# A change to a kernel

A Trainium2 kernel in raw Bass. Each change is traced through the code before it is run; then its result is given, and at the end why.

## The inputs

From the reference program:

~~~python
D_MODEL = 1024
BATCH = 1
SEQ = 128
DEPTH = 2
DEC_BATCH = 1
DEC_SEQ = 128
PAST_LEN = 128
GRID_W = 64
N_LAYERS_A = (DEPTH + 1) // 2
N_LAYERS_B = DEPTH // 2
A_HEADS = 8
A_DQK = 128
A_DV = 256
A_QK = A_HEADS * A_DQK
A_VW = A_HEADS * A_DV
A_IN_COLS = 2 * A_QK + 2 * A_VW + 4 * A_HEADS
A_CONV = 5
A_CHUNK = 64
B_CONV = 31
D_FF = 3584
N_EXPERTS = 8
TOP_K = 2
EPS = 1e-6
POS_THETA = 10000.0
kernel_name = 'hybrid_mlstm_conformer_diffusion_step'
_drawn_inputs = setup_inputs
def setup_inputs(seed: int = 0) -> dict:
    key = jax.random.key(seed)
    ks = jax.random.split(key, 32)
    nrm = lambda k, shape, s: jax.random.normal(k, shape, jnp.float32) * s
    gain = lambda k, shape: 1.0 + nrm(k, shape, 0.02)
    D = D_MODEL
    return {
        'x_prompt': nrm(ks[0], (BATCH, SEQ, D), 1.0),
        'x_sample': nrm(ks[1], (DEC_BATCH, DEC_SEQ, D), 1.0),
        'state_C': nrm(ks[2], (DEC_BATCH, N_LAYERS_A, 2, A_HEADS, A_DQK, A_DV), 0.5),
        'state_n': nrm(ks[3], (DEC_BATCH, N_LAYERS_A, 2, A_HEADS, A_DQK), 0.5),
        'state_m': nrm(ks[4], (DEC_BATCH, N_LAYERS_A, 2, A_HEADS), 1.0),
        'c': nrm(ks[5], (DEC_BATCH, D), 1.0),
        'c_ctx': nrm(ks[6], (D,), 1.0),
        'w_ada': nrm(ks[7], (DEPTH, D, 6 * D), 0.5 * D ** -0.5),
        'b_ada': nrm(ks[8], (DEPTH, 6 * D), 0.02),
        'norm_mix': gain(ks[9], (DEPTH, D)),
        'norm_ffn': gain(ks[10], (DEPTH, D)),
        'a_w_in': nrm(ks[11], (N_LAYERS_A, D, A_IN_COLS), D ** -0.5),
        'a_w_conv': nrm(ks[12], (N_LAYERS_A, A_CONV, 2 * A_QK), A_CONV ** -0.5),
        'a_b_gate': jnp.array([0.0, 3.0, 0.0, 3.0], jnp.float32)[None, :, None]
                    + nrm(ks[13], (N_LAYERS_A, 4, A_HEADS), 0.1),
        'a_gn': gain(ks[14], (N_LAYERS_A, A_VW)),
        'a_w_out': nrm(ks[15], (N_LAYERS_A, A_VW, D), A_VW ** -0.5),
        'b_w_pw1': nrm(ks[16], (N_LAYERS_B, D, 2 * D), D ** -0.5),
        'b_w_dw': nrm(ks[17], (N_LAYERS_B, B_CONV, D), B_CONV ** -0.5),
        'b_b_dw': nrm(ks[18], (N_LAYERS_B, D), 0.02),
        'b_norm': gain(ks[19], (N_LAYERS_B, D)),
        'b_w_pw2': nrm(ks[20], (N_LAYERS_B, D, D), D ** -0.5),
        'ff_w1': nrm(ks[21], (N_LAYERS_A, D, 2 * D_FF), D ** -0.5),
        'ff_w2': nrm(ks[22], (N_LAYERS_A, D_FF, D), D_FF ** -0.5),
        'moe_router': nrm(ks[23], (N_LAYERS_B, D, N_EXPERTS), D ** -0.5),
        'moe_w1': nrm(ks[24], (N_LAYERS_B, N_EXPERTS, D, 2 * D_FF), D ** -0.5),
        'moe_w2': nrm(ks[25], (N_LAYERS_B, N_EXPERTS, D_FF, D), D_FF ** -0.5),
        'norm_out': gain(ks[26], (D,)),
    }
def setup_inputs(seed=0):
    import zlib
    import numpy as np
    out = dict(_drawn_inputs(seed))
    spreads = {}
    factors = {'state_C': 4.525,
     'state_n': 8.0,
     'state_m': 6.698,
     'norm_ffn': 4.118,
     'a_gn': 6.973,
     'b_b_dw': 8.0,
     'b_norm': 6.695,
     'norm_out': 2.791}
    for name, (base, spread) in spreads.items():
        noise = np.random.default_rng([zlib.crc32(name.encode()), seed]).standard_normal(out[name].shape)
        drawn = base * np.exp(spread * noise) if base else spread * noise
        out[name] = __import__('jax').numpy.asarray(drawn.astype(out[name].dtype))
    for name, factor in factors.items():
        out[name] = (out[name] * factor).astype(out[name].dtype)
    return out
~~~

## The kernel

This version passes the check below. Parts that the changes do not touch are left out, as marked.

~~~python
import numpy as np
import concourse.bass as bass
from concourse import mybir
from contextlib import ExitStack
P = 128
D = 1024
KD = D // P
G = 2
T = G * P
HEADS = 8
DV = 256
DVA = DV + 1
DIR = 2
FF = 3584
FC = FF // P
EXPERTS = 8
# ... lines 17 to 20 left out
ROWS = 32 * (DIR - 1) + HEADS
BIG = 1e30
SLOTS = 7
STAGE = 3072
MIX = 2048
ADA_TILES = 4
# ... lines 27 to 67 left out
ST_MOE = ST_PW2 + N_PW2
ROW = 512
GROUPS = FF // ROW
GC = ROW // P
PER = STAGE // ROW
EXPERT_ROWS = []
# ... lines 74 to 82 left out
GATHER_ROW = 156
CUT = 3
CUTS = len(EXPERT_ROWS) // CUT
W_BUFS = 4
FF_CUTS = 2 * FC
FRONT = CUT * ROW // P
def behind(row):
    return min(row // CUT + W_BUFS, CUTS)
# ... lines 91 to 103 left out
C_DESC = C_MASK + DIR * P
C_EPS = C_DESC + G * EXPERTS
C_TRI = C_EPS + 1
C_IOTA = C_TRI + P
# ... lines 108 to 114 stand in the diff
    ALU = mybir.AluOpType
    ACT = mybir.ActivationFunctionType
    X = mybir.AxisListType.X
    ctx = ExitStack()
    with ctx:
        def sb(name, *shape):
            return ctx.enter_context(nc.sbuf_tensor(name, list(shape), f32))
        def sem(name):
            return ctx.enter_context(nc.semaphore(name))
        ring = sb("ring", P, SLOTS, STAGE)
        x = sb("x", P, G, D)
        xn = sb("xn", P, G, D)
        hT = sb("hT", P, KD, T)
        gate_b = sb("gate_b", P, G * D)
        so = sb("so", P, 2 * HEADS, T)
        vec = sb("vec", P, V_ALL)
        cst = sb("cst", P, C_ALL)
        rc = sb("rc", ROWS, 4)
        wg = so[:, :, :].rearrange("p c t -> p (c t)")[:, 0:KD * 2 * ROWS].rearrange("p (k w r) -> p k w r", k=KD, w=2)
        wr = sb("wr", P, KD, EXPERTS)
        silu_c = sb("silu_c", P, KD, 32)
        ce = sb("ce", P, KD * G)
        cd = sb("cd", P, KD * G)
        mod = sb("mod", P, 12, KD, G)
        scl = sb("scl", P, 4, KD, G)
        ss = sb("ss", P, G)
        rstd = sb("rstd", P, G)
        mean = sb("mean", P, G)
        half = sb("half", P, G)
# ... lines 144 to 154 stand in the diff
            n = int(np.prod(shape))
            a = work[0:rows, at[0]:at[0] + n]
            at[0] += n
            assert at[0] <= WORK
            if len(shape) == 1:
                return a
            names = "abcd"[:len(shape)]
            return a.rearrange(f"p ({' '.join(names)}) -> p {' '.join(names)}",
                               **{k: v for k, v in zip(names, shape)})
# ... lines 164 to 167 left out
        row = carve(8, P, rows=ROWS)
        nat = carve(8, P, rows=ROWS)
        col = carve(6, ROWS)
# ... lines 171 to 206 left out
        xi = carve(D)
        y_sb = carve(D)
# ... lines 209 to 213 left out
        sel = carve(G, EXPERTS)
        place = carve(G, EXPERTS)
        spill = carve(G, EXPERTS)
# ... lines 217 to 222 stand in the diff
        gain_out = work[:, 0:D]
        th = carve(ROW)
        sg = carve(ROW)
        hid_tok = carve(ROW)
        more = OVER + 1
# ... lines 228 to 233 stand in the diff
        ones = cst[:, C_ONE:C_ONE + P]
        mask = cst[:, C_MASK:C_MASK + DIR * P].rearrange("p (d t) -> p d t", d=DIR)
        desc = cst[:, C_DESC:C_DESC + G * EXPERTS].rearrange("p (g e) -> p g e", g=G)
        eps = cst[:, C_EPS:C_EPS + 1]
        tri = cst[:, C_TRI:C_TRI + P]
        iota = cst[:, C_IOTA:C_IOTA + P]
        htok = xn
        first.close()
        def part(name, *shape):
            return ctx.enter_context(nc.sbuf_tensor(name, list(shape), f32r))
        w_hi, w_lo = part("w_hi", P, W_BUFS, CUT * ROW), part("w_lo", P, W_BUFS, CUT * ROW)
        hg = part("hg", P, 2, KD, P)
        hg_hi, hg_lo = hg[:, 0, :, :], hg[:, 1, :, :]
        hid = part("hid", P, 4, ROW)
        hid_hi, hid_lo = hid[:, 0:2, :], hid[:, 2:4, :]
        hT_hi = hg[:, :, :, :].rearrange("p a k t -> p (a k t)").rearrange("p (k t) -> p k t", t=T)
        hT_lo = [hid[:, 2:4, :].rearrange("p a (k t) -> p (a k) t", t=T), part("hT_lo", P, KD // 2, T)[:, :, :]]
        og_hi, og_lo = (a.rearrange(n).rearrange("p (s c t) -> p s c t", s=4, c=2)
                        for a, n in ((hg[:, :, :, :], "p a k t -> p (a k t)"), (hid[:, :, :], "p a n -> p (a n)")))
# ... lines 253 to 258 stand in the diff
        no_in = sem("no_in")
        loaded = [sem(f"loaded{i}") for i in range(SLOTS)]
        stage_used = sem("stage_used")
# ... lines 262 to 285 left out
        u_done, e_done, act_done = sem("u_done"), sem("e_done"), sem("act_done")
# ... lines 287 to 292 left out
        sel_ready, pos_psum, plan_ready = sem("sel_ready"), sem("pos_psum"), sem("plan_ready")
        htok_psum, htok_ready0, htok_ready1 = sem("htok_psum"), sem("htok_ready0"), sem("htok_ready1")
        gathered, hg_hi_ready, hg_ready, y_ready = sem("gathered"), sem("hg_hi_ready"), sem("hg_ready"), sem("y_ready")
# ... lines 296 to 301 stand in the diff
        hid_turned, hid_hi_ready, hid_ready = sem("hid_turned"), sem("hid_hi_ready"), sem("hid_ready")
        block = ctx.enter_context(nc.Block())
        def slot(n):
            return n % SLOTS
# ... lines 306 to 317 left out
        def _(sp):
            def load(src, base, count, width, first=0):
                def one(n, row, j):
                    sp.wait_ge(stage_used, n - SLOTS + 1)
                    sp.dma_start(ring[:, slot(base + j), 0:width],
                                 src[bass.ds(row, 1), :, :].rearrange("o p n -> (o p) n")
                                 ).then_inc(loaded[slot(base + j)], 16)
                turns = count // SLOTS
                if turns > 1:
                    with sp.Fori(0, turns) as i:
                        for j in range(SLOTS):
                            one(i * SLOTS + (base + j), i * SLOTS + (first + j), j)
                else:
                    turns = 0
                for j in range(turns * SLOTS, count):
                    one(base + j, first + j, j)
            sp.dma_start(vec[:, :], vecs).then_inc(vec_in, 16)
            for n in range(SLOTS):
                if n == 2:
                    sp.dma_start(x[:, :, :], x_in).then_inc(x_in_s, 16)
                    sp.dma_start(gate[:, 1, :], pos).then_inc(pos_in, 16)
                    sp.dma_start(cst[:, :], consts).then_inc(cst_in, 16)
                sp.dma_start(ring[:, n, 0:MIX], mix[n]).then_inc(loaded[n], 16)
            load(mix, SLOTS, ST_FF - SLOTS, MIX, SLOTS)
            load(ff, ST_FF, FC, STAGE)
            load(mix, ST_PW1, ST_MOE - ST_PW1, MIX, ST_FF)
            def expert_stage(m, row, j):
                sp.dma_start(ring[:, slot(ST_MOE + j), :], moe[bass.ds(row, 1), :, :].rearrange("o p n -> (o p) n")
                             ).then_inc(loaded[slot(ST_MOE + j)], 16)
# ... lines 347 to 365 stand in the diff
            pool.memset(half[:, :], -0.5)
            pool.memset(silu_c[:, :, :], 0.0).then_inc(silu_zero, 1)
            pool.memset(vaug[:, :, :, DV:DVA], 1.0).then_inc(memsets, 1)
# ... lines 369 to 376 left out
            def norm_root(q):
                pool.wait_ge(ss_ready, q + 1)
                pool.wait_ge(ss1_ready, q + 1)
                pool.tensor_scalar(mean[:, :], ss[:, :], EPS, None, ALU.add).then_inc(mean_ready, 1)
                roots[0] += 1
                pool.wait_ge(mean_ready, roots[0])
                pool.tensor_tensor(rstd[:, :], mean[:, :], half[:, :], ALU.pow).then_inc(rstd_ready, 1)
# ... lines 384 to 387 left out
            for it in range(ITS):
                h, g = it // 2, it % 2
                pool.wait_ge(hs_squared, it + 1)
                pool.tensor_scalar(mean[:, 0:1], small[:, 4:5], EPS, None, ALU.add).then_inc(mean_ready, 1)
                roots[0] += 1
                pool.wait_ge(mean_ready, roots[0])
                pool.tensor_tensor(small[:, 6:7], mean[:, 0:1], half[:, 0:1], ALU.pow).then_inc(hs_root, 1)
                if g == 1 and h + 2 < HEADS:
                    pool.wait_ge(num_done, it + 1)
                    state_in(h + 2)
# ... lines 398 to 404 stand in the diff
            pool.memset(pad31, 0.0).then_inc(memsets, 1)
            norm_root(2)
            norm_root(3)
            pool.wait_ge(xg_zeroed, 16 * ZEROED)
# ... lines 409 to 411 left out
            for j in range(2):
                for g in range(G):
                    n = j * G + g
                    pool.indirect_dma_start(xg[:, :], bass.IndirectOffsetOnAxis(ap=dest[:, n:n + 1], axis=0),
                                            htok[:, g, :], None).then_inc(xg_stored, 16)
# ... lines 417 to 427 stand in the diff
                for j in range(2):
                    n = 2 * G + j * G + g
                    pool.indirect_dma_start(picked[:, j, g, :], None, yg[:, :],
                                            bass.IndirectOffsetOnAxis(ap=dest[:, n:n + 1], axis=0)
# ... lines 432 to 434 left out
        def _(act):
            n_chain = [0]
            def link(ins):
                n_chain[0] += 1
                ins.then_inc(act_chain, 1)
                act.wait_ge(act_chain, n_chain[0])
            act.wait_ge(vec_in, 16)
            act.activation(ce[:, :], vec[:, V_COND:V_COND + KD * G], ACT.Exp, scale=-1.0).then_inc(cond_exp, 1)
# ... lines 443 to 451 left out
            def norm_turn(q):
                square_sum(q)
                act.activation(xn[:, 0, :], x[:, 0, :], ACT.Copy, scale=rstd[:, 0:1]).then_inc(xn0_ready, 1)
                turn_out(q)
            def turn_out(q):
                for b in range(2):
# ... lines 458 to 460 left out
                    for i in range(4):
                        k = 4 * b + i
                        act.activation(hT[:, k, 0:P], ps[:, YB + b, i * P:(i + 1) * P], ACT.Identity,
                                       scale=scl[:, q, k, 0:1], bias=mod[:, 3 * q, k, 0:1]).then_inc(hT0_ready, 1)
            def gate_copies(q):
                for i in range(4):
# ... lines 467 to 469 left out
                    act.activation(gate[:, i // 2, (i % 2) * 512:(i % 2 + 1) * 512], ps[:, i, :],
                                   ACT.Copy).then_inc(gateb_ready, 1)
            def ada_evict(w, stage):
                act.wait_ge(stage_used, stage + 1)
                if w >= 1:
                    act.wait_ge(ada_turned, w)
                act.activation(ada_rows, ps[:, MODB, :], ACT.Copy).then_inc(ada_out, 1)
            act.wait_ge(cst_in, 16)
            square_sum(0)
            act.activation(xn[:, 0, :], x[:, 0, :], ACT.Copy, scale=rstd[:, 0:1]).then_inc(xn0_ready, 1)
# ... lines 480 to 482 left out
            act.activation(gate_tok, ps[:, UB + 1, 0:G * 2 * ROWS], ACT.Copy).then_inc(gates_out, 1)
            def qk_out(h):
                act.wait_ge(stage_used, IN_STAGE[3 * h] + 1)
# ... lines 486 to 502 left out
            def qk_tanh(h):
# ... lines 504 to 506 left out
                act.activation(eq[:, h % 2, :, :], ca[:, h % 2, :, :], ACT.Tanh, scale=0.5).then_inc(qk_exp, 1)
            def v_out(h):
                act.wait_ge(stage_used, IN_STAGE[3 * h + 1] + 1)
                act.activation(vaug[:, h % 2, :, 0:DV], ps[:, MISC, :].rearrange("p (g v) -> p g v", g=G), ACT.Copy
                               ).then_inc(proj_out, 1)
            def o_out(h):
                act.wait_ge(stage_used, IN_STAGE[3 * h + 2] + 1)
                act.activation(so[:, 2 * h:2 * h + 2, :], ps[:, MISC, :].rearrange("p (c t) -> p c t", c=2), ACT.Tanh,
                               scale=0.5).then_inc(proj_out, 1)
# ... lines 516 to 536 left out
            act.activation(row[:, 2:4, :], rt[:, 4, :, :], ACT.Exp, scale=-1.0).then_inc(gate_exps, 1)
            act.activation(row[:, 4, :], row[:, 7, :], ACT.Exp, scale=-1.0, bias=rc[:, 2:3]).then_inc(gate_exps, 1)
# ... lines 539 to 541 left out
            for h in range(HEADS):
# ... lines 543 to 547 left out
                act.activation(stc[:, h % 2, :, :], ps[:, QB:QB + 2, 0:DVA], ACT.Copy).then_inc(qc_used, 1)
# ... lines 549 to 571 left out
            act.wait_ge(xg_zeroed, 16 * ZEROED)
# ... lines 573 to 575 left out
            for s in range(N_OUT):
                n = ST_OUT + s
                if s >= 4:
                    act.wait_ge(stage_used, ST_OUT + s - 3)
                act.activation(og_hi[:, s % 4, :, :], so[:, 2 * s:2 * s + 2, :], ACT.Copy).then_inc(og_hi_ready, 1)
                act.wait_ge(loaded[slot(n)], 16 * (n // SLOTS + 1))
                for j in range(2):
                    b = (2 * s + j) % W_BUFS
                    if s >= 2:
                        if j == 0:
                            act.wait_ge(out_used, s - 1)
                        else:
                            act.wait_ge(stage_used, ST_OUT + s - 1)
                    act.activation(w_hi[:, b, 0:D], ring[:, slot(n), j * D:(j + 1) * D], ACT.Copy).then_inc(out_hi, 1)
                if s == 3:
                    gate_copies(0)
            def ff_high(c, j):
                n = ST_FF + c
                act.wait_ge(loaded[slot(n)], 16 * (n // SLOTS + 1))
                if c >= 2:
                    if j == 0:
                        act.wait_ge(front_used, c - 1)
                    else:
                        act.wait_ge(stage_used, ST_FF + c - 1)
                act.activation(w_hi[:, (2 * c + j) % W_BUFS, :], ring[:, slot(n), j * CUT * ROW:(j + 1) * CUT * ROW],
                               ACT.Copy).then_inc(hi_ready, 1)
            act.wait_ge(out_used, N_OUT - 1)
            ff_high(0, 0)
            act.wait_ge(stage_used, ST_OUT + N_OUT - 1)
            ff_high(0, 1)
            norm_turn(1)
            for b in range(2):
# ... lines 608 to 610 left out
                act.activation(hT_hi[:, ks, :], hT[:, ks, :], ACT.Copy).then_inc(hT_hi_ready, 1)
# ... lines 612 to 631 left out
            for s in range(N_PW1):
                act.wait_ge(stage_used, pw1_stage(s) + 1)
                act.activation(fe[:, s % 2, :], ps[:, UB + s % 2, T:2 * T], ACT.Tanh, scale=0.5).then_inc(glu_exp, 1)
# ... lines 635 to 649 left out
            act.activation(rb, rb, ACT.Exp, scale=-0.5).then_inc(rb_ready, 1)
            for k in range(KD):
                act.wait_ge(z_ready, k + 1)
                act.activation(ez[:, k, :], z[:, k, :], ACT.Tanh, scale=0.5).then_inc(ez_ready, 1)
# ... lines 654 to 658 left out
            for b in range(2):
                act.wait_ge(htok_psum, b + 1)
                act.activation(htok[:, 0, b * 512:(b + 1) * 512], ps[:, YB + b, :], ACT.Copy).then_inc(htok_ready0, 1)
            def hg_high(i):
                act.wait_ge(gathered, i + 1)
                act.activation(hg_hi, ps[:, UB:UB + 2, :].rearrange("p b (k t) -> p (b k) t", k=4), ACT.Copy
                               ).then_inc(hg_hi_ready, 1)
            def last_output(i):
                act.wait_ge(stage_used, i * CUTS + ST_MOE)
                act.activation(y_sb.rearrange("p (b n) -> p b n", b=2), ps[:, YB:YB + 2, :], ACT.Copy
                               ).then_inc(y_ready, 1)
                act.wait_ge(y_ready, i + 1)
# ... lines 671 to 680 stand in the diff
                    for q in range(GROUPS):
# ... lines 682 to 691 stand in the diff
                        if s % 2 == 0:
                            act.wait_ge(loaded[sl], i * (16 * FC // SLOTS) + 16 * ((ST_MOE + s // 2) // SLOTS + 1))
# ... lines 694 to 701 stand in the diff
            act.wait_ge(fin_ready, 1)
            act.dma_start(y_out[:, 1, :], xn[:, 1, :]).then_inc(y_stored, 16)
            act.wait_ge(fin_ready, 2)
            act.dma_start(y_out[:, 0, :], xn[:, 0, :]).then_inc(y_stored, 16)
# ... lines 706 to 710 left out
        def _(dve):
            n_chain = [0]
            def link(ins):
                n_chain[0] = n_chain[0] + 1
                ins.then_inc(dve_chain, 1)
                dve.wait_ge(dve_chain, n_chain[0])
            STT, TT, TS = dve.scalar_tensor_tensor, dve.tensor_tensor, dve.tensor_scalar
            dve.wait_ge(cond_exp, 1)
            link(TS(cd[:, :], ce[:, :], 1.0, None, ALU.add))
# ... lines 720 to 725 left out
            TT(x[:, 1, :], x[:, 1, :], gate[:, 1, :], ALU.add).then_inc(x_ready, 1)
            def modulation(w):
# ... lines 728 to 737 left out
                else:
# ... lines 739 to 741 left out
                    STT(scl[:, q, :, :], mod[:, v, :, :], 1.0, vec[:, gain:gain + KD].unsqueeze(2).to_broadcast([P, KD, G]),
                        ALU.add, ALU.mult).then_inc(mod_ready, 1)
            def square_sum(q):
                dve.tensor_tensor_reduce(out=xn[:, 1, :], in0=x[:, 1, :], in1=x[:, 1, :], scale=1.0 / D, scalar=0.0,
                                         op0=ALU.mult, op1=ALU.add, accum_out=ss[:, 1:2]).then_inc(ss1_ready, 1)
                dve.wait_ge(rstd_ready, q + 1)
            def norm(q):
                dve.wait_ge(x_ready, q + 1)
                square_sum(q)
                TS(xn[:, 1, :], x[:, 1, :], rstd[:, 1:2], None, ALU.mult).then_inc(xn1_ready, 1)
            def norm_turn(q):
                if q > 0:
                    norm(q)
                for b in range(2):
# ... lines 756 to 758 left out
                    for i in range(4):
                        k = 4 * b + i
                        TS(hT[:, k, P:T], ps[:, YB + 2 + b, i * P:(i + 1) * P], scl[:, q, k, 1:2], mod[:, 3 * q, k, 1:2],
                           ALU.mult, ALU.add).then_inc(hT1_ready, 1)
# ... lines 763 to 769 left out
            STT(rt[:, 4, :, :], rt[:, 3, :, :], -1.0, rt[:, 3, :, :], ALU.mult, ALU.min).then_inc(gate_abs, 1)
# ... lines 771 to 794 left out
            TT(rt[:, 4, :, :], rt[:, 3, :, :], row[:, 6:8, :], ALU.add).then_inc(gate_M, 1)
# ... lines 796 to 804 left out
            def gate_columns():
# ... lines 806 to 809 left out
                TS(kscale[:, 0, :], kscale[:, 0, :], Q_SCALE, None, ALU.mult).then_inc(cols_ready, 1)
# ... lines 811 to 814 left out
            def masked(it):
                dve.wait_ge(front, it + 1)
                TT(tmp[:, it % 2, :, :], ps[:, UB + it % 2, P:3 * P].rearrange("p (d t) -> p d t", d=DIR), mask,
                   ALU.add).then_inc(tmp_ready, 1)
# ... lines 819 to 845 left out
            def head_sum(it):
# ... lines 847 to 862 left out
                STT(hs, src[:, 1, 0:DV], small[:, 15:16], h0, ALU.mult, ALU.add).then_inc(num_used, 1)
            def head_normed(it):
# ... lines 865 to 867 left out
                TS(hn, hs, small[:, 6:7], None, ALU.mult).then_inc(hn_ready, 1)
# ... lines 869 to 906 left out
            def residual(q, last_stage, scale=1.0):
                dve.wait_ge(stage_used, last_stage)
# ... lines 909 to 913 left out
                TT(x[:, :, :], x[:, :, :], gate, ALU.add).then_inc(x_ready, 1)
            def ff_low(c, j):
                n = 2 * c + j
                dve.wait_ge(hi_ready, n + 1)
                TT(w_lo[:, n % W_BUFS, :], ring[:, slot(ST_FF + c), j * CUT * ROW:(j + 1) * CUT * ROW],
                   w_hi[:, n % W_BUFS, :].bitcast(f32), ALU.subtract).then_inc(split_ready, 1)
# ... lines 920 to 933 left out
            for b in range(2):
                ks = slice(4 * b, 4 * b + 4)
                dve.wait_ge(hT_hi_ready, b + 1)
                TT(hT_lo[b], hT[:, ks, :], hT_hi[:, ks, :].bitcast(f32), ALU.subtract).then_inc(hT_lo_ready, 1)
            for c in range(FC):
                for j in range(2):
                    if c + 1 < FC:
                        ff_low(c + 1, j)
                    if j == 0:
                        dve.wait_ge(e_done, c + 1)
                        up = ps[:, UB + c % 2, T:2 * T]
# ... lines 945 to 947 left out
                        TT(ff_lo[:, c % 2, :], fact[:, c % 2, :], ff_hi[:, c % 2, :].bitcast(f32), ALU.subtract
                           ).then_inc(act_done, 1)
# ... lines 950 to 952 left out
            for s in range(N_PW1):
# ... lines 954 to 984 left out
                dve.wait_ge(dve_chain, n_chain[0])
                TT(out, out, sums[1], ALU.add).then_inc(cv_ready, 1)
# ... lines 987 to 1004 left out
            for j in range(2):
                link(dve.tensor_reduce(tk[:, j, :], cur, X, ALU.max))
                link(TT(key, cur, bc(tk[:, j, :]), ALU.is_equal))
                link(TT(key, key, desc, ALU.mult))
                link(dve.tensor_reduce(tk[:, 4 + j, :], key, X, ALU.max))
                link(TT(oh[:, j, :, :], desc, bc(tk[:, 4 + j, :]), ALU.is_equal))
                if j == 0:
                    link(STT(l2, oh[:, 0, :, :], -3e38, lg, ALU.mult, ALU.add))
                    cur = l2
            TT(sel, oh[:, 0, :, :], oh[:, 1, :, :], ALU.add).then_inc(sel_ready, 1)
            TT(tk[:, 2, :], tk[:, 1, :], tk[:, 0, :], ALU.subtract).then_inc(route_gap, 1)
# ... lines 1016 to 1018 left out
            dve.wait_ge(route_exp, 1)
            link(TS(tk[:, 6, :], tk[:, 3, :], 1.0, None, ALU.add))
            link(dve.reciprocal(tk[:, 7, :], tk[:, 6, :]))
# ... lines 1022 to 1052 stand in the diff
                TT(hg_lo, ps[:, UB:UB + 2, :].rearrange("p b (k t) -> p (b k) t", k=4),
# ... lines 1054 to 1081 stand in the diff
                link(TS(picked[:, 0, g, :], picked[:, 0, g, :], tk[:, 7, g:g + 1], None, ALU.mult))
                link(STT(picked[:, 1, g, :], picked[:, 1, g, :], tk[:, 8, g:g + 1], picked[:, 0, g, :], ALU.mult, ALU.add))
                link(TT(picked[:, 0, g, :], picked[:, 1, g, :], gate[:, g, :], ALU.mult))
                ins = TT(x[:, g, :], x[:, g, :], picked[:, 0, g, :], ALU.add)
# ... lines 1086 to 1090 left out
            STT(xn[:, 1, :], x[:, 1, :], rstd[:, 1:2], no, ALU.mult, ALU.mult).then_inc(fin_ready, 1)
            dve.wait_ge(xn0_ready, 5)
            TT(xn[:, 0, :], xn[:, 0, :], no, ALU.mult).then_inc(fin_ready, 1)
        @block.tensor
        def _(pe):
            def arrived(n, j=None):
                j = n if j is None else j
                sl = slot(j)
# ... lines 1099 to 1102 left out
            def ada(a, n):
# ... lines 1104 to 1110 left out
                ins.then_inc(stage_used, 1)
            def ada_turn(w):
# ... lines 1113 to 1115 left out
                rows = ident.rearrange("p (j r) -> p j r", j=ADA_TILES)[:, :, 0:G]
# ... lines 1117 to 1160 left out
            def project(s):
# ... lines 1162 to 1177 left out
                ins.then_inc(stage_used, 1)
# ... lines 1179 to 1278 left out
            def down(src, base, stages, src_ready=None):
                for s in range(stages):
# ... lines 1281 to 1290 left out
                    ins.then_inc(stage_used, 1)
# ... lines 1292 to 1298 left out
            for s in range(N_OUT):
                pe.wait_ge(og_lo_ready, s + 1)
                for j in range(2):
# ... lines 1302 to 1309 left out
                    ins.then_inc(stage_used if j else out_used, 1)
# ... lines 1311 to 1315 left out
            def up_part(c):
                if c >= 2:
                    pe.wait_ge(act_done, c - 1)
                for j in range(2):
                    for k in range(KD):
                        i, n = divmod(j * KD + k, FRONT)
                        if n == 0:
                            pe.wait_ge(split_ready, 2 * c + i + 1)
# ... lines 1324 to 1330 left out
            def down_part(c):
                b = (2 * c + 1) % W_BUFS
                pe.wait_ge(act_done, c + 1)
# ... lines 1334 to 1339 left out
                ins.then_inc(stage_used, 1)
# ... lines 1341 to 1366 left out
            for s in range(N_PW1):
# ... lines 1368 to 1374 left out
                ins.then_inc(stage_used, 1)
# ... lines 1376 to 1415 left out
            def gather(i):
                pe.wait_ge(xi_in, i * 16 + 16)
                for k in range(KD):
                    ins = pe.transpose(ps[:, UB + k // 4, (k % 4) * P:(k % 4 + 1) * P], xi[:, k * P:(k + 1) * P], ident)
                ins.then_inc(gathered, 1)
            def product(out, hi, lo, w, start, stop):
                w = (slice(None), w[0], slice(w[1], w[1] + ROW))
# ... lines 1423 to 1436 stand in the diff
                            if q == 0:
                                pe.wait_ge(y_ready, i + 1)
# ... lines 1439 to 1447 stand in the diff
                        ins.then_inc(u_done, 1)
                    if r in TURN_ROW:
                        t = TURN_ROW.index(r)
                        pe.wait_ge(act_done, i * GROUPS + (FC + t + 1))
# ... lines 1452 to 1459 stand in the diff
    cst = np.zeros((P, C_ALL), np.float32)
    cst[:, C_ID:C_ID + P] = np.eye(P)
    cst[:, C_ONE:C_ONE + P] = 1.0
# ... lines 1463 to 1472 left out
    quarter = D // 4
    freqs = (np.float32(10000.0) ** (-np.arange(quarter, dtype=np.float32) / quarter)).astype(np.float32)
    ar, ac = r[:, None] * freqs, c[:, None] * freqs
    pos = np.zeros((P, D), np.float32)
    pos[:, :] = np.concatenate([np.sin(ar), np.cos(ar), np.sin(ac), np.cos(ac)], axis=-1)
    return cst, pos
def kernel(**inputs):
# ... lines 1480 to 1488 left out
    consts, pos = _constants()
# ... lines 1490 to 1523 left out
        for r, (kind, q, k, half) in enumerate(EXPERT_ROWS):
# ... lines 1525 to 1544 left out
~~~

## The check

Each version is built for the chip and then run in the instruction-level simulator with its race detector on. The run must end, and the outputs must be finite and agree with the reference within bounds. A version can fail by a data race, a semaphore race, a deadlock, NaN or inf, wrong values, a read of memory that it has not written, or a refusal by the build. The simulator fills memory that was never written with NaN and refuses most reads of bytes that still belong to an earlier tile.

## Change 1, to the kernel above

~~~diff
--- before.py
+++ after.py
@@ -108,7 +108,11 @@
 C_ALL = C_IOTA + P
 OVER = (2 * G * P - 1) // (P + 1)
 ITEMS = EXPERTS + OVER
-ZEROED = ITEMS + 1 + OVER
+SIDE = 64
+SMALL = EXPERTS - 1
+P_ITEMS, P_EXPERT, P_BIG, P_LOADS, P_ALL = 0, 1, SMALL + OVER, SMALL + OVER + 1, SMALL + OVER + 2
+YG_ZERO = SMALL + 2
+ZEROED = ITEMS + 1 + ITEMS + 2 - YG_ZERO
 def mlstm_conformer_kernel(nc, vecs, consts, rowc, x_in, pos, w_gate, w_router, mix, ff, moe, c0, norm_out,
                            y_out, c_out, m_out):
     f32 = mybir.dt.float32
@@ -144,11 +148,11 @@
         small = sb("small", P, 16)
         f32r = mybir.dt.float32r
         first = ExitStack()
-        plan_f = sb("plan_f", P, 8)
-        plan = ctx.enter_context(nc.sbuf_tensor("plan", [1, 8], mybir.dt.int32))
+        plan_f = sb("plan_f", P, P_ALL)
+        plan = ctx.enter_context(nc.sbuf_tensor("plan", [1, P_ALL], mybir.dt.int32))
         dest = ctx.enter_context(nc.sbuf_tensor("dest", [P, 2 * 2 * G], mybir.dt.uint32))
         xg = nc.dram_tensor("xg", [(ITEMS + 1) * P, D], f32)
-        yg = nc.dram_tensor("yg", [(ITEMS + 1) * P, D], f32)
+        yg = nc.dram_tensor("yg", [(ITEMS + 2) * P, D], f32)
         work = first.enter_context(nc.sbuf_tensor("work", [P, WORK], f32))
         at = [0]
         def carve(*shape, rows=P):
@@ -217,6 +221,10 @@
         chosen = carve(2, G, EXPERTS)
         at_row = carve(2, G)
         over = carve(4, EXPERTS)
+        ranks = carve(7, EXPERTS)
+        one_of = carve(4)
+        side_x = carve(KD, SIDE)
+        side_th, side_sg, side_tok = carve(ROW // 2), carve(ROW // 2), carve(ROW // 2)
         assert at[0] <= 2 * HEADS * T
         at[0] = 0
         work = hT[:, :, :].rearrange("p k t -> p (k t)")
@@ -228,6 +236,8 @@
         hit = carve(more, EXPERTS)
         hit_desc = carve(more, EXPERTS)
         has, who = carve(more), carve(more)
+        side_y = xn[:, 0, 0:ROW]
+        side_hid = xn[:, 0, ROW:2 * ROW].rearrange("p (q c h t) -> p q c h t", q=2, c=2, h=2)
         picked = ring[:, 0:2, 0:G * D].rearrange("p j (g n) -> p j g n", g=G)
         gate = gate_b[:, 0:G * D].rearrange("p (g d) -> p g d", g=G)
         ident = cst[:, C_ID:C_ID + P]
@@ -253,6 +263,7 @@
         ff_hi, ff_lo = (hid[:, _n, :].rearrange("p (c t) -> p c t", t=T) for _n in range(2))
         ps = ctx.enter_context(nc.psum_tensor("ps", [P, 8, 512], f32))
         MODB, MISC, UB, YB, QB = 0, 1, 2, 4, 6
+        BIG_UP, SIDE_UP, SIDE_Y = 1, 3, 7
         TAPB = 5
         ADA_AT_COL = 480
         vec_in, cst_in, x_in_s, pos_in, late_in = sem("vec_in"), sem("cst_in"), sem("x_in_s"), sem("pos_in"), sem("late_in")
@@ -296,6 +307,10 @@
         zeros_ready, xg_zeroed, dest_ready, xg_stored = (sem("zeros_ready"), sem("xg_zeroed"), sem("dest_ready"),
                                                          sem("xg_stored"))
         all_stored = sem("all_stored")
+        side_in, side_turned, side_x_ready = sem("side_in"), sem("side_turned"), sem("side_x_ready")
+        side_tanh, side_chain, side_done = sem("side_tanh"), sem("side_chain"), sem("side_done")
+        side_hid_turned, side_hid_ready = sem("side_hid_turned"), sem("side_hid_ready")
+        side_y_ready, side_y_stored = sem("side_y_ready"), sem("side_y_stored")
         xi_in, yg_stored, picked_in = sem("xi_in"), sem("yg_stored"), [sem("picked_in0"), sem("picked_in1")]
         hi_ready, split_ready, front_used = sem("hi_ready"), sem("split_ready"), sem("front_used")
         hT_hi_ready, hT_lo_ready = sem("hT_hi_ready"), sem("hT_lo_ready")
@@ -347,19 +362,32 @@
             for m in range(SLOTS):
                 sp.wait_ge(stage_used, ST_MOE + m - SLOTS + 1)
                 expert_stage(m, m, m)
-            with sp.Fori(1, (EXPERTS - 1) * FC // SLOTS) as i:
+            with sp.Fori(1, FC // SLOTS) as i:
                 for j in range(SLOTS):
                     sp.wait_ge(split_ready, i * (2 * SLOTS) + (FF_CUTS + 2 * (j - SLOTS + 1)))
                     expert_stage(i * SLOTS + j, i * SLOTS + j, j)
             sp.wait_ge(plan_ready, 1)
-            items = sp.value_load(plan[0:1, 7:8], min_val=1, max_val=1 + OVER)
-            with sp.Fori(0, items) as k:
-                e = sp.value_load(plan[0:1, bass.ds(k + 1, 1)], min_val=0, max_val=EXPERTS - 1)
+            loads = sp.value_load(plan[0:1, P_LOADS:P_LOADS + 1], min_val=SMALL - 1, max_val=SMALL - 1 + OVER)
+            with sp.Fori(0, loads) as k:
+                e = sp.value_load(plan[0:1, bass.ds(k + P_EXPERT, 1)], min_val=0, max_val=EXPERTS - 1)
                 with sp.Fori(0, FC // SLOTS) as i:
                     for j in range(SLOTS):
-                        sp.wait_ge(split_ready, k * CUTS + i * (2 * SLOTS)
-                                   + (FF_CUTS + (EXPERTS - 1) * CUTS + 2 * (j - SLOTS + 1)))
+                        sp.wait_ge(split_ready, k * CUTS + i * (2 * SLOTS) + (FF_CUTS + CUTS + 2 * (j - SLOTS + 1)))
                         expert_stage(None, e * FC + i * SLOTS + j, j)
+            big = sp.value_load(plan[0:1, P_BIG:P_BIG + 1], min_val=1, max_val=EXPERTS - 1)
+            for j in range(SLOTS):
+                sp.wait_ge(split_ready, loads * CUTS + (FF_CUTS + CUTS + 2 * (j - SLOTS + 1)))
+                expert_stage(None, big * FC + j, j)
+            with sp.Fori(1, FC // SLOTS) as i:
+                for j in range(SLOTS):
+                    sp.wait_ge(stage_used, loads * CUTS + i * (2 * SLOTS) + (ST_MOE + CUTS + 2 * (j - SLOTS + 1)))
+                    expert_stage(None, big * FC + i * SLOTS + j, j)
+            rows = sp.snap((loads + 3) * P)
+            sp.wait_ge(side_y_ready, 1)
+            for n in range(2):
+                sp.dma_start(yg[bass.ds(rows, SIDE), :].rearrange("t (h s n) -> t h s n", h=2, s=2)[:, :, n, :],
+                             side_y[n * SIDE:(n + 1) * SIDE, :].rearrange("t (h n) -> t h n", h=2)
+                             ).then_inc(side_y_stored, 16)
         @block.gpsimd
         def _(pool):
             pool.memset(zeros, 0.0).then_inc(zeros_ready, 1)
@@ -398,7 +426,7 @@
                 if it < ITEMS + 1:
                     pool.dma_start(xg[it * P:(it + 1) * P, :], zeros).then_inc(xg_zeroed, 16)
                 elif it < ZEROED:
-                    i = it - OVER
+                    i = it - ITEMS - 1 + YG_ZERO
                     pool.dma_start(yg[i * P:(i + 1) * P, :], zeros).then_inc(xg_zeroed, 16)
             norm_root(1)
             pool.wait_ge(x_ready, 3)
@@ -417,11 +445,14 @@
             pool.wait_ge(xg_stored, 64)
             pool.dma_start(xi, xg[0:P, :]).then_inc(xi_in, 16)
             pool.wait_ge(plan_ready, 1)
-            items = pool.value_load(plan[0:1, 0:1], min_val=EXPERTS, max_val=ITEMS)
+            items = pool.value_load(plan[0:1, P_ITEMS:P_ITEMS + 1], min_val=SMALL, max_val=SMALL + OVER)
             with pool.Fori(0, items) as i:
                 pool.wait_ge(gathered, i + 1)
                 pool.dma_start(xi, xg[bass.ds((i + 1) * P, P), :]).then_inc(xi_in, 16)
-            pool.wait_ge(yg_stored, items * 16 + 16)
+            pool.wait_ge(gathered, items + 1)
+            pool.dma_start(xi[0:SIDE, :], xg[bass.ds((items + 1) * P, SIDE), :]).then_inc(side_in, 16)
+            pool.wait_ge(yg_stored, items * 16 + 32)
+            pool.wait_ge(side_y_stored, 32)
             pool.tensor_tensor(mean[:, :], half[:, :], half[:, :], ALU.add).then_inc(all_stored, 1)
             pool.wait_ge(all_stored, 1)
             for g in range(G):
@@ -671,10 +702,14 @@
                 act.dma_start(yg[bass.ds(i * P, P), :], y_sb).then_inc(yg_stored, 16)
             hg_high(0)
             act.wait_ge(plan_ready, 1)
-            items = act.value_load(plan[0:1, 0:1], min_val=EXPERTS, max_val=ITEMS)
-            with act.Fori(0, items) as i:
+            items = act.value_load(plan[0:1, P_ITEMS:P_ITEMS + 1], min_val=SMALL, max_val=SMALL + OVER)
+            def expert(i, big):
                 for s in range(CUTS + 1):
                     if s == W_BUFS:
+                        if big:
+                            act.wait_ge(side_turned, 1)
+                            act.activation(side_x, ps[:, SIDE_UP, :].rearrange("p (k t) -> p k t", t=SIDE), ACT.Copy
+                                           ).then_inc(side_x_ready, 1)
                         last_output(i)
                     if s == STORED_CUT:
                         act.wait_ge(yg_stored, i * 16 + 16)
@@ -682,10 +717,17 @@
                         if s == behind(UP_END[q]):
                             act.wait_ge(u_done, i * GROUPS + (FC + q + 1))
                             act.activation(th, ps[:, 2 * (q % 2), :], ACT.Tanh, scale=0.5).then_inc(e_done, 1)
+                            if big:
+                                act.activation(side_th, ps[:, SIDE_UP, 0:ROW // 2], ACT.Tanh, scale=0.5
+                                               ).then_inc(side_tanh, 1)
                         if s == behind(TURN_ROW[q]):
                             act.wait_ge(hid_turned, i * GROUPS + (q + 1))
                             act.activation(hid_hi[:, q % 2, :], ps[:, 6, :], ACT.Copy).then_inc(hid_hi_ready, 1)
-                    if s == behind(GATHER_ROW):
+                            if big:
+                                act.wait_ge(side_hid_turned, q + 1)
+                                act.activation(side_hid[:, q % 2, :, :, :].rearrange("p c h t -> p (c h t)"),
+                                               ps[:, BIG_UP, 0:ROW // 2], ACT.Copy).then_inc(side_hid_ready, 1)
+                    if s == behind(GATHER_ROW) and not big:
                         hg_high(i + 1)
                     if s < CUTS:
                         sl = slot(ST_MOE + s // 2)
@@ -694,8 +736,11 @@
                         act.wait_ge(stage_used, i * CUTS + (ST_MOE + s - W_BUFS + 1))
                         act.activation(w_hi[:, s % W_BUFS, :], ring[:, sl, s % 2 * CUT * ROW:(s % 2 + 1) * CUT * ROW],
                                        ACT.Copy).then_inc(hi_ready, 1)
-            last_output(items)
-            act.wait_ge(act_done, items * GROUPS + FC)
+            with act.Fori(0, items) as i:
+                expert(i, False)
+            expert(items, True)
+            last_output(items + 1)
+            act.wait_ge(act_done, items * GROUPS + (FC + GROUPS))
             act.dma_start(gain_out, norm_out).then_inc(no_in, 16)
             square_sum(4)
             act.activation(xn[:, 0, :], x[:, 0, :], ACT.Copy, scale=rstd[:, 0:1]).then_inc(xn0_ready, 1)
@@ -1022,31 +1067,53 @@
             link(TT(tk[:, 8, :], tk[:, 7, :], tk[:, 3, :], ALU.mult))
             dve.wait_ge(pos_psum, 1)
             count, is_over, rank, order = (over[:, n, :] for n in range(4))
+            key8, big, cap, slots, base, jump, moved = (ranks[:, n, :] for n in range(7))
+            top, big_desc, items = one_of[:, 0:1], one_of[:, 1:2], one_of[:, 2:3]
+            desc0, number = desc[:, 0, :], iota[:, 0:EXPERTS]
+            def row_bc(a):
+                return a.unsqueeze(1).to_broadcast([P, G, EXPERTS])
             link(dve.tensor_copy(count, ps[:, MISC, G * EXPERTS:(G + 1) * EXPERTS]))
-            link(TS(is_over, count, float(P), None, ALU.is_gt))
+            link(STT(key8, count, float(EXPERTS), desc0, ALU.mult, ALU.add))
+            link(dve.tensor_reduce(top, key8[:, 1:EXPERTS], X, ALU.max))
+            link(TT(big, key8, top.to_broadcast([P, EXPERTS]), ALU.is_equal))
+            link(TS(cap, big, float(SIDE), float(P), ALU.mult, ALU.add))
+            link(TT(is_over, count, cap, ALU.is_gt))
+            TT(moved, big, desc0, ALU.mult)
+            dve.tensor_copy(slots, number)
             link(dve.tensor_tensor_scan(rank, cst[:, C_ONE:C_ONE + EXPERTS], is_over, 0.0, ALU.mult, ALU.add))
+            dve.tensor_reduce(big_desc, moved, X, ALU.add)
+            TS(items, rank[:, EXPERTS - 1:EXPERTS], float(SMALL), None, ALU.add)
             link(TT(order, is_over, rank, ALU.mult))
+            link(TS(slots[:, SMALL:EXPERTS], big_desc, -1.0, float(EXPERTS), ALU.mult, ALU.add))
+            link(STT(moved, slots, -1.0, items.to_broadcast([P, EXPERTS]), ALU.mult, ALU.add))
+            link(TT(moved, moved, big, ALU.mult))
+            link(TT(slots, slots, moved, ALU.add))
+            TS(base, slots, float(P), None, ALU.mult)
+            link(STT(jump, order, float(P), cap, ALU.mult, ALU.subtract))
+            link(TT(jump, jump, base, ALU.subtract))
             pos = ps[:, MISC, 0:G * EXPERTS].rearrange("p (g e) -> p g e", g=G)
-            link(STT(spill, order.unsqueeze(1).to_broadcast([P, G, EXPERTS]), -2.0, desc, ALU.add, ALU.add))
-            link(STT(spill, pos, float(P), spill, ALU.is_ge, ALU.mult))
-            link(TT(spill, spill, desc, ALU.subtract))
-            link(STT(place, spill, float(P), pos, ALU.mult, ALU.add))
+            TS(jump, jump, float((SMALL - 1) * P), None, ALU.add)
+            link(TT(spill, pos, row_bc(cap), ALU.is_ge))
+            link(TT(spill, spill, row_bc(jump), ALU.mult))
+            link(TT(spill, spill, row_bc(base), ALU.add))
+            link(TT(place, spill, pos, ALU.add))
             link(TT(chosen, oh, place.unsqueeze(1).to_broadcast([P, 2, G, EXPERTS]), ALU.mult))
             link(dve.tensor_reduce(at_row, chosen, X, ALU.add))
             for n in range(2):
                 ins = TS(dest[:, n * 2 * G:(n + 1) * 2 * G], at_row.rearrange("p j g -> p (j g)"),
-                         float((EXPERTS + n) * P), None, ALU.add)
+                         float(n * P), None, ALU.add)
             ins.then_inc(dest_ready, 1)
             link(TT(hit, order.unsqueeze(1).to_broadcast([P, more, EXPERTS]),
                     iota[:, 1:1 + more].unsqueeze(2).to_broadcast([P, more, EXPERTS]), ALU.is_equal))
             link(TT(hit_desc, hit, desc[:, 0, :].unsqueeze(1).to_broadcast([P, more, EXPERTS]), ALU.mult))
             dve.tensor_reduce(has, hit, X, ALU.add)
             link(dve.tensor_reduce(who, hit_desc, X, ALU.add))
-            STT(plan_f[:, 2:2 + OVER], has[:, 0:OVER], float(EXPERTS), who[:, 0:OVER], ALU.mult, ALU.subtract)
-            dve.memset(plan_f[:, 1:2], float(EXPERTS - 1))
-            dve.memset(plan_f[:, 5:7], 0.0)
-            link(TS(plan_f[:, 0:1], rank[:, EXPERTS - 1:EXPERTS], float(EXPERTS), None, ALU.add))
-            link(TS(plan_f[:, 7:8], rank[:, EXPERTS - 1:EXPERTS], 1.0, None, ALU.add))
+            STT(plan_f[:, SMALL:SMALL + OVER], has[:, 0:OVER], float(EXPERTS), who[:, 0:OVER], ALU.mult, ALU.subtract)
+            link(STT(plan_f[:, P_EXPERT:SMALL], desc0[:, 1:SMALL], -1.0, big[:, 1:SMALL], ALU.add, ALU.mult))
+            TT(plan_f[:, P_EXPERT:SMALL], plan_f[:, P_EXPERT:SMALL], number[:, 1:SMALL], ALU.add)
+            dve.tensor_copy(plan_f[:, P_ITEMS:P_ITEMS + 1], items)
+            TS(plan_f[:, P_BIG:P_BIG + 1], big_desc, -1.0, float(EXPERTS), ALU.mult, ALU.add)
+            link(TS(plan_f[:, P_LOADS:P_LOADS + 1], items, -1.0, None, ALU.add))
             dve.tensor_copy(plan[0:1, :], plan_f[0:1, :]).then_inc(plan_ready, 1)
             def hg_low(i):
                 dve.wait_ge(hg_hi_ready, i + 1)
@@ -1054,28 +1121,41 @@
                    hg_hi.bitcast(f32), ALU.subtract).then_inc(hg_ready, 1)
             hg_low(0)
             dve.wait_ge(plan_ready, 1)
-            items = dve.value_load(plan[0:1, 0:1], min_val=EXPERTS, max_val=ITEMS)
+            items = dve.value_load(plan[0:1, P_ITEMS:P_ITEMS + 1], min_val=SMALL, max_val=SMALL + OVER)
             start = n_chain[0]
-            with dve.Fori(0, items) as i:
+            def expert(i, big):
                 for s in range(CUTS + 1):
                     for q in range(GROUPS):
                         b = 2 * (q % 2)
+                        up = BIG_UP if big else b + 1
                         if s == behind(UP_END[q]):
                             dve.wait_ge(e_done, i * GROUPS + (FC + q + 1))
                             n_chain[0] = i * GROUPS + (start + q)
                             link(STT(sg, th, 1.0, ps[:, b, :], ALU.add, ALU.mult))
-                            STT(hid_tok, sg, 0.5, ps[:, b + 1, :], ALU.mult, ALU.mult).then_inc(act_done, 1)
+                            STT(hid_tok, sg, 0.5, ps[:, up, :], ALU.mult, ALU.mult).then_inc(act_done, 1)
+                            if big:
+                                n = ROW // 2
+                                dve.wait_ge(side_tanh, q + 1)
+                                STT(side_sg, side_th, 1.0, ps[:, SIDE_UP, 0:n], ALU.add, ALU.mult).then_inc(side_chain, 1)
+                                dve.wait_ge(side_chain, q + 1)
+                                STT(side_tok, side_sg, 0.5, ps[:, SIDE_UP, n:2 * n], ALU.mult, ALU.mult
+                                    ).then_inc(side_done, 1)
                         if s == behind(TURN_ROW[q]):
                             dve.wait_ge(hid_hi_ready, i * GROUPS + (q + 1))
                             TT(hid_lo[:, q % 2, :], ps[:, 6, :], hid_hi[:, q % 2, :].bitcast(f32), ALU.subtract
                                ).then_inc(hid_ready, 1)
-                    if s == behind(GATHER_ROW):
+                    if s == behind(GATHER_ROW) and not big:
                         hg_low(i + 1)
                     if s < CUTS:
                         dve.wait_ge(hi_ready, i * CUTS + (FF_CUTS + s + 1))
                         TT(w_lo[:, s % W_BUFS, :], ring[:, slot(ST_MOE + s // 2), s % 2 * CUT * ROW:(s % 2 + 1) * CUT * ROW],
                            w_hi[:, s % W_BUFS, :].bitcast(f32), ALU.subtract).then_inc(split_ready, 1)
-            n_chain[0] = items * GROUPS + start
+            with dve.Fori(0, items) as i:
+                expert(i, False)
+            expert(items, True)
+            dve.wait_ge(stage_used, items * CUTS + (ST_MOE + CUTS))
+            dve.tensor_copy(side_y, ps[:, SIDE_Y, :]).then_inc(side_y_ready, 1)
+            n_chain[0] = items * GROUPS + (start + GROUPS)
             dve.wait_ge(gateb_ready, 16)
             for g in range(G):
                 dve.wait_ge(picked_in[g], 32)
@@ -1423,14 +1503,27 @@
                 return three(out, hi, lo, w_hi[w], w_lo[w], start, stop)
             gather(0)
             pe.wait_ge(plan_ready, 1)
-            items = pe.value_load(plan[0:1, 0:1], min_val=EXPERTS, max_val=ITEMS)
-            with pe.Fori(0, items) as i:
+            items = pe.value_load(plan[0:1, P_ITEMS:P_ITEMS + 1], min_val=SMALL, max_val=SMALL + OVER)
+            def side(bank, col, tokens_64, w, start, stop):
+                n = ROW // 2
+                for h in range(2):
+                    ins = pe.matmul(ps[h * SIDE:(h + 1) * SIDE, bank, col * n:(col + 1) * n], tokens_64, w[:, h * n:(h + 1) * n],
+                                    start=start, stop=stop)
+                return ins
+            def side_gather():
+                pe.wait_ge(side_in, 16)
+                for k in range(KD):
+                    ins = pe.transpose(ps[:, SIDE_UP, k * SIDE:(k + 1) * SIDE], xi[0:SIDE, k * P:(k + 1) * P],
+                                       ident[0:SIDE, 0:SIDE])
+                ins.then_inc(side_turned, 1)
+            def expert(i, big):
                 pe.wait_ge(hg_ready, i + 1)
                 for r, (kind, q, k, half) in enumerate(EXPERT_ROWS):
                     s = r // CUT
                     if r % CUT == 0:
                         pe.wait_ge(split_ready, i * CUTS + (FF_CUTS + s + 1))
                     w = (s % W_BUFS, (r % CUT) * ROW)
+                    raw = ring[:, slot(ST_MOE + r // PER), r % PER * ROW:(r % PER + 1) * ROW]
                     if kind == "down":
                         if (k, half) == (0, 0):
                             pe.wait_ge(hid_ready, i * GROUPS + (q + 1))
@@ -1439,9 +1532,26 @@
                         c = slice(k * P, (k + 1) * P)
                         ins = product(ps[:, YB + half, :], hid_hi[:, q % 2, c], hid_lo[:, q % 2, c], w,
                                       (q, k) == (0, 0), (q, k) == (GROUPS - 1, GC - 1))
+                        if big:
+                            if (k, half) == (0, 0):
+                                pe.wait_ge(side_hid_ready, q + 1)
+                            ins = side(SIDE_Y, half, side_hid[:, q % 2, k % 2, k // 2, :], raw, (q, k, half) == (0, 0, 0),
+                                       (q, k, half) == (GROUPS - 1, GC - 1, 1))
                     else:
-                        ins = product(ps[:, 2 * (q % 2) + (kind == "up"), :], hg_hi[:, k, :], hg_lo[:, k, :], w,
-                                      k == 0, k == KD - 1)
+                        up = kind == "up"
+                        if big and up and k == 0 and q >= 1:
+                            pe.wait_ge(side_hid_ready, q)
+                        bank = BIG_UP if big and up else 2 * (q % 2) + up
+                        ins = product(ps[:, bank, :], hg_hi[:, k, :], hg_lo[:, k, :], w, k == 0, k == KD - 1)
+                        if big:
+                            if r == 0:
+                                side_gather()
+                            if not up and k == 0:
+                                if q == 0:
+                                    pe.wait_ge(side_x_ready, 1)
+                                else:
+                                    pe.wait_ge(side_done, q)
+                            ins = side(SIDE_UP, int(up), side_x[:, k, :], raw, k == 0, k == KD - 1)
                     if r % CUT == CUT - 1:
                         ins.then_inc(stage_used, 1)
                     if r in UP_END:
@@ -1452,8 +1562,16 @@
                         for c in range(GC):
                             ins = pe.transpose(ps[:, 6, c * P:(c + 1) * P], hid_tok[:, c * P:(c + 1) * P], ident)
                         ins.then_inc(hid_turned, 1)
-                    if r == GATHER_ROW:
+                        if big:
+                            pe.wait_ge(side_done, t + 1)
+                            for c in range(2):
+                                ins = pe.transpose(ps[:, BIG_UP, c * P:(c + 1) * P], side_tok[:, c * P:(c + 1) * P], ident)
+                            ins.then_inc(side_hid_turned, 1)
+                    if r == GATHER_ROW and not big:
                         gather(i + 1)
+            with pe.Fori(0, items) as i:
+                expert(i, False)
+            expert(items, True)
 _INPUTS = ("vecs", "consts", "rowc", "x_in", "pos", "w_gate", "w_router", "mix", "ff", "moe", "c0", "norm_out")
 _OUTPUTS = (("y_out", (P, G, D)), ("c_out", (HEADS, P, DIR, DVA)), ("m_out", (ROWS, 1)))
 def _constants():
~~~

### Trace

1. Hunks in order.
 - Constants: OVER = 511//129 = 3, ITEMS = 11, SMALL = 7, P_BIG = 10, P_LOADS = 11, P_ALL = 12, YG_ZERO = 9, ZEROED = 16.
 - Buffers: `plan_f` and `plan` grow to 12 columns, `yg` to 13 blocks. `ranks`, `one_of`, `side_x`, `side_th/sg/tok` are carved; `side_y` and `side_hid` lie on `xn[:, 0]`.
 - Banks: BIG_UP 1, SIDE_UP 3, SIDE_Y 7. Ten new semaphores.
 - SP: new load order and the `side_y` stores. Pool: zeroing index, `side_in`, waits.
 - ACT, DVE, PE: the loop body becomes `expert(i, big)`, run `items` times plus once for the busiest of experts 1..7, with a 64-row side product. DVE: new plan arithmetic.

2. Plan values. With desc = 8 - e (the old `has*EXPERTS - who` confirms it), `key8` = 8*count + desc. Can expert 0 tie with `top`? Its key is 0 mod 8, while keys of 1..7 are not, so `big` is one-hot.
 - `slots` starts as 0..7; column 7 becomes 8 - big_desc = e_big, then the big expert's slot becomes `items`. If expert 7 is big, it ends at `items` too.
 - `plan_f[1:7]` = (7-e)*big + e, giving 7 where e is big: the same swap. Columns 7..9 take spill experts, 0, 10 and 11 the scalars: all 12 are written before the copy.
 - A spilled position: pos + base + (128*order - cap - base + 768) = (order+6)*128 + (pos-cap), the slot of item 6+order. A big expert holding 256 tokens spills 64. Four overflows would need at least 516 assignments of 512. The arithmetic agrees.

3. Unlinked DVE operations in that chain. `moved` and `slots` precede the linked scan; `big_desc` and `items` precede linked `order`; `base` precedes linked `jump`; `TS(jump, ...)` precedes linked `spill`. The Trainium skill gives VectorE a strict FIFO and says a semaphore is needed for a read after write; each consumer follows a linked later operation. `spill` and `place` each read one PSUM tensor (`pos`), which is legal.

4. DRAM rows. Items reach 10. Side input is xg rows 11*128..+64 of 12*128. Output of item i goes to block i+1, so block `items`+1 for the big item and `(loads + 3) * P` = (items+2)*128 for its side, at most 1600 of 1664. dest for yg adds one block, which matches. Zeroing it = 12..15 gives i = 9..12; blocks 0..8 are always stored since items >= 7. Stores number items+2, so `items * 16 + 32` is met exactly; side stores give 32. Nothing leaves the tensors.

5. SP ring reuse. CUTS = 56. Big stage j (0..6) replaces stage 21+j of item `loads`, whose splits end at FF_CUTS + 56*loads + 44 + 2j. The wait is `loads * CUTS + FF_CUTS + CUTS + 2*(j-6)`, the same number. Item `loads` is not big, so PE reads no raw ring there.
 - For i = 1, j = 0: wait ST_MOE + 56*(loads+1) + 2, the two cuts of big stage 0. For i = 3, j = 6: ... + 42, stage 20's end. The last `ins` of a cut is the side matmul, so raw reads are covered. `raw` arrival follows from `split_ready` through `hi_ready` and `loaded`.

6. Start of the big item. The last small item gathers for index `items`: xi_in total 16*(items+1) meets it. Pool waits `gathered` items+1, then loads `xi[0:SIDE]`. PE waits `hg_ready` items+1, so banks 2 and 3 have been read before `side_gather` writes bank 3.
 - Does PE's `side_x_ready` wait close a cycle? ACT reaches s = 4 needing only previous-item stages for cuts 0..3; PE needs cut 0 to post `side_turned`. No cycle.

7. Bank 3 rotation. Trips q = 0, 1, 6: gate k = 0 waits `side_done` q, raised after DVE read both halves of bank 3. ACT reads `side_th` input after `u_done`; DVE reads bank 3 only after `side_tanh`, and meanwhile reads banks 0/2 and 1. Rewriting `side_th` follows `side_done` through PE.
 - Gate (columns 0..255) and up (256..511) both use `start` at k == 0. The Trainium skill says such a start clears the bits of the whole bank in the written quadrants. If rows alternated gate and up, gate sums would be lost. The row list is left out; the `UP_END` marker and the k == 0 waits suit gate rows finishing before up rows, but do not prove it.

8. Bank 1 rotation. Up of q waits `side_hid_ready` q, raised after ACT evicts the turn of q-1. That turn is issued after row TURN_ROW[q-1], left out; a row inside up(q) would hang PE, one no later than its gate rows would not. hid_tok has one buffer, so the turn lies before UP_END[q]. ACT's step TURN//3 + 4 needs only cuts before TURN//3, so its own `stage_used` waits add no cycle. Writing bank 1 at the turn follows `act_done` and `side_done`, after DVE's read of `ps[:, up, :]`.

9. Side layout. Partition h*64+t, column n is hidden h*256+n. Transpose chunk c gives hidden (2h+c)*128+p, and down reads `k % 2, k // 2`: c and h, correct. SIDE_Y starts only at (0,0,0), for both quadrant pairs; half 1 then finds clear bits and overwrites, as the Trainium skill describes. Output column half*512 + h*256 + n equals SP's `(h s n)` split. M = 64 at output partitions 0 and 64 is a permitted column position; both operands are fp32.

10. Overlays. `side_hid` and `side_y` overwrite `htok[:, 0]`, whose scatter ended at `xg_stored` 64 before any `xi_in`. `side_hid[q % 2]` is rewritten with the same alternation as `hid_hi`. `square_sum(4)` reuses xn, its lines left out; the final x needs `picked_in`, issued after `side_y_stored`. `gain_out` overlays th and sg; `act_done` FC + 7*(items+1) is exactly the last count.

11. Chain counts: link in trip items sets items*7 + start + q, finally items*7 + start + 7, matching. The added carves are 56 + 4 + 512 + 768 = 1340 floats beside xi and y_sb (2048) within an asserted 4096; unseen carves prevent an exact total. The tensors `plan_f` and `plan` themselves grow by 32 bytes a partition together.

12. No printed line shows a fault. The riskiest access is the side product in bank 3, closed by `pe.wait_ge(side_done, q)`, and the reuse of bank 1, closed by `pe.wait_ge(side_hid_ready, q)`. The unseen row order leaves some doubt. A pass is forecast.

Verdict before the run: it passes the check (chance of passing: 73 in 100).

### Result

The version passed the check. It also gave the right result on a Trainium2 chip.

## Why change 1 passed

A near version failed with a data race:

~~~text
PsumBankConflict: PSUM bank conflict (core 0): PE WRITE(ps) and the earlier Activation READ(ps) both use PSUM bank 3, partitions 0-31, and nothing orders them: the earlier instruction is Activation instruction #907 and engine PE is only synchronized with Activation instructions through #906.
Prior Instruction I-2051 : ACT Activation wait:S[gathered]>=R[Activation_tmp_2048] out=[dt.float32r@hg_set:[[2048, 128], [1, 1024]]] in=[dt.float32@ps_set+1024:[[4096, 128], [1, 1024]], 0, 1, 0] func=ActivationFunctionType.Copy  update:S[hg_hi_ready]++1
[cut]
~~~

From that version to this one:

~~~diff
--- before.py
+++ after.py
@@ -1511,4 +1511,10 @@
                                     start=start, stop=stop)
                 return ins
+            def side_gather():
+                pe.wait_ge(side_in, 16)
+                for k in range(KD):
+                    ins = pe.transpose(ps[:, SIDE_UP, k * SIDE:(k + 1) * SIDE], xi[0:SIDE, k * P:(k + 1) * P],
+                                       ident[0:SIDE, 0:SIDE])
+                ins.then_inc(side_turned, 1)
             def expert(i, big):
                 pe.wait_ge(hg_ready, i + 1)
@@ -1539,4 +1545,6 @@
                         ins = product(ps[:, bank, :], hg_hi[:, k, :], hg_lo[:, k, :], w, k == 0, k == KD - 1)
                         if big:
+                            if r == 0:
+                                side_gather()
                             if not up and k == 0:
                                 if q == 0:
@@ -1564,9 +1572,4 @@
             with pe.Fori(0, items) as i:
                 expert(i, False)
-            pe.wait_ge(side_in, 16)
-            for k in range(KD):
-                ins = pe.transpose(ps[:, SIDE_UP, k * SIDE:(k + 1) * SIDE], xi[0:SIDE, k * P:(k + 1) * P],
-                                   ident[0:SIDE, 0:SIDE])
-            ins.then_inc(side_turned, 1)
             expert(items, True)
 _INPUTS = ("vecs", "consts", "rowc", "x_in", "pos", "w_gate", "w_router", "mix", "ff", "moe", "c0", "norm_out")
~~~

The likeliest place to break was the first write of the side product into bank 3. `hg_high(items)` and `hg_low(items)` both read `ps[:, UB:UB + 2, :]`, which is banks 2 and 3, and `side_gather` writes its transposes into `SIDE_UP`, bank 3.

In the near version those transposes stood before `expert(items, True)`, behind only `pe.wait_ge(side_in, 16)`. The Pool issues that load after `gathered` reaches items + 1. PE itself raises that count, so it shows that the gather was written and not that ACT has read it. The message names that pair: a PE write against the ACT copy that waits on `gathered` and updates `hg_hi_ready`, in bank 3.

In this version `side_gather()` runs at r == 0, after `pe.wait_ge(hg_ready, i + 1)`. DVE raises `hg_ready` in `hg_low`, after it has waited for `hg_hi_ready`, so both reads are ordered ahead of the transposes. The first side matmul in bank 3 then waits for `side_x_ready`, and later groups wait for `side_done`.

The rule that decides it is in the message, and the Trainium skill's PSUM page says the same: two engines on one bank and quadrant must be ordered. This version passed in the simulator and, separately, on a chip; the near version on a chip: not run.

The trace in hindsight. Step 6 decided it: `hg_ready` at items + 1 is waited for before `side_gather` writes bank 3, which is exactly the order the near version lacked. The closing step named later uses of banks 3 and 1 as riskiest, but step 6 had closed the actual risk.

Step 7 is false in "Trips q = 0, 1, 6: gate k = 0 waits `side_done` q": at q = 0 the code waits for `side_x_ready` 1, and `side_done` is waited for at q = 1 to 6.

Steps 7 and 8 rested on the left-out row order, step 10 partly on the left-out `square_sum`, and step 11 on unseen carves. The pass settles those doubts for this version.

To carry over. When a new write reuses a PSUM bank, check that its engine waits for a semaphore raised after every reader of the old contents. A load that was triggered by the old contents' producer does not show this.
